# A change to a kernel

A Trainium2 kernel in raw Bass. Each change is traced through the code before it is run; then its result is given, and at the end why.

## The inputs

From the reference program:

~~~python
D_MODEL = 1024
BATCH = 1
SEQ = 1024
DEPTH = 2
A_HEADS = 4
A_HEAD_DIM = 64
A_WIDTH = A_HEADS * 2 * A_HEAD_DIM
Q_BLOCK = 128
B_WIDTH = 512
B_GROUPS = 4
B_GROUP_DIM = B_WIDTH // B_GROUPS
B_CHUNK = 128
C_HEADS = 8
C_HEAD_DIM = 64
C_WIDTH = C_HEADS * C_HEAD_DIM
C_PATTERNS = ((128, 1), (512, 4), (2048, 16))
C_BLOCK = 128
N_BRANCH = 3
BRANCH_WIDTH = 512
IN_COLS = 4 * A_WIDTH + 3 * B_WIDTH + 4 * C_WIDTH + N_BRANCH * D_MODEL
ROPE_THETA = 500000.0
ROPE_FRAC = 4
EPS = 1e-6
N_META = 16
D_MIX = 1024
FOURIER_HEADS = 4
FOURIER_HEAD_DIM = 64
D_FOURIER = FOURIER_HEADS * FOURIER_HEAD_DIM
POOL_WINDOWS = (2, 4, 8, 16)
N_POOL_GROUPS = 4
POOL_GROUP_DIM = 64
D_POOL = N_POOL_GROUPS * POOL_GROUP_DIM
MLA_HEADS = 4
QK_NOPE_DIM = 128
QK_ROPE_DIM = 64
V_HEAD_DIM = 128
D_ATTN = MLA_HEADS * V_HEAD_DIM
Q_LORA_RANK = 384
KV_LORA_RANK = 256
ROPE_THETA_2 = 10000.0
QUERY_BLOCK = 128
NORM_EPS = 1e-6
_drawn_inputs = setup_inputs
def setup_inputs(seed=0):
    out = dict(first_inputs(seed))
    for name, value in second_inputs(seed + 1).items():
        if name != "x":
            out[name + "_2"] = value
    return out
def setup_inputs(seed=0):
    import zlib
    import numpy as np
    out = dict(_drawn_inputs(seed))
    spreads = {}
    factors = {'lam_q1': 2.75,
     'lam_k1': 3.082,
     'lam_q2': 3.207,
     'subln_g': 4.276,
     'sgu_ln_g': 7.336,
     'sgu_ln_b': 8.0,
     'norm_w_2': 4.424,
     'pool_scale_2': 8.0,
     'q_norm_w_2': 8.0,
     'kv_norm_w_2': 8.0,
     'final_norm_w_2': 2.832}
    for name, (base, spread) in spreads.items():
        noise = np.random.default_rng([zlib.crc32(name.encode()), seed]).standard_normal(out[name].shape)
        drawn = base * np.exp(spread * noise) if base else spread * noise
        out[name] = __import__('jax').numpy.asarray(drawn.astype(out[name].dtype))
    for name, factor in factors.items():
        out[name] = (out[name] * factor).astype(out[name].dtype)
    return out
~~~

## The kernel

This version passes the check below. Parts that the changes do not touch are left out, as marked.

~~~python
import math
from contextlib import ExitStack
import numpy as np
import concourse.bass as bass
from concourse import mybir
F32 = mybir.dt.float32
F32R = mybir.dt.float32r
I32 = mybir.dt.int32
ALU = mybir.AluOpType
ACT = mybir.ActivationFunctionType
AX = mybir.AxisListType
P = 128
D = 1024
S = 1024
META = 16
L2 = S + META
# ... lines 17 to 31 left out
       "cq": 3584, "ck": 4096, "cv": 4608, "cz": 5120, "gl": 5632}
# ... lines 33 to 40 stand in the diff
LP = 640
COL2 = {"f": 0, "fg": 256, "p": 512, "pg": 768, "cq": 1024, "ckv": 1408, "kr": 1664, "ag": 1728}
def width(key):
    return {"uq": 384, "uk": 256, "uv": 256}.get(key[0], 1024) if key[0] != "dft" else KC[key[2]][1] * (3 if key[3] == 0 else 2)
NR = 3
# ... lines 46 to 57 left out
def memory(nc, t):
    m = Memory()
    m.nc, m.t = nc, t
    def at(name, off, shape, dt=F32):
        return at_offset(m, name, off, shape, dt)
    o = 16512
    h0 = o
# ... lines 65 to 68 left out
    m.Y = (at("Yhi", o, [P, 4, L2], F32R), at("Ylo", o + 16640, [P, 4, L2], F32R))
# ... lines 70 to 81 left out
    m.vec = at("vec", o, [P, 128])
    o += 512
    m.st = at("st", o, [P, 192])
    o += 768
    free0 = o
    m.pj = [nc.alloc_psum_tensor(f"pj{i}", (P, 512), F32) for i in range(2)]
    m.pS = nc.alloc_psum_tensor("pS", (P, 2048), F32)
    m.pt = nc.alloc_psum_tensor("pt", (P, 512), F32)
    m.po = nc.alloc_psum_tensor("po", (P, 512), F32)
# ... lines 91 to 113 left out
    m.ntmp = [at(f"ntmp1{i}", o + 8192 + 2048 * i, [P, 512]) for i in range(4)]
# ... lines 115 to 126 left out
    m.YA = (at("YAhi", h0, [P, 4, L2], F32R), at("YAlo", h0 + 16640, [P, 4, L2], F32R))
    o = h0 + 33280
    m.qn = (at("qnhi", o, [P, L2], F32R), at("qnlo", o + 4160, [P, L2], F32R)); o += 8320
    m.qr = (at("qrhi", o, [P, L2], F32R), at("qrlo", o + 4160, [P, L2], F32R)); o += 8320
# ... lines 131 to 137 stand in the diff
    s2 = o
# ... lines 139 to 148 stand in the diff
    m.z = (at("zhi", o + 8320, [P, L2], F32R), at("zlo", o + 12480, [P, L2], F32R)); o += 20480
# ... lines 150 to 156 stand in the diff
    m.fc = [at(f"fc{i}", o + 512 * i, [P, P]) for i in range(6)]; o += 3072
# ... lines 158 to 162 left out
    m.QN = (at("QNhi", o, [P, 3, L2], F32R), at("QNlo", o + 12480, [P, 3, L2], F32R))
# ... lines 164 to 170 stand in the diff
    m.SGa = at("SGa", o, [P, 352]); o += 1408
    m.ob2 = at("ob2", o, [P, P]); o += 512
    m.V2 = [v0, at("V21", o, [P, 9, P])]
    o = r2
# ... lines 175 to 187 stand in the diff
        self.nc, self.ctx, self.known = nc, ctx, known
# ... lines 189 to 193 left out
    def add(self, name, step):
        self.counts[name] = self.counts.get(name, 0) + step
        return self.counts[name]
# ... lines 197 to 200 left out
    def wait_ge(self, event):
        told = self.signals.known.get(event)
        if told is None:
            return
        name, value, source, place = told
        if self.met.get(source, 0) < place:
            self.met[source] = place
            self.e.wait_ge(self.signals.sem(name), value)
    def tick(self, name, *which):
        sem = SHARED.get(name, name)
        value = self.signals.add(sem, 1)
        self.place += 1
        self.newest = (sem, value, self.name, self.place)
        self.signals.events[(name, *which)] = self.newest
        return self.signals.sem(sem), 1
    def landing(self, name, *event):
        value = self.signals.add(name, 16)
        self.signals.events[event] = (name, value, name, value)
        return self.signals.sem(name), 16
# ... lines 220 to 222 left out
class Unit(dict):
    def __getattr__(self, name):
        return self.get(name)
def chunk(make, key, tiles, **more):
    box = {}
    return [Unit(kind="proj", make=make, key=key, box=box, i=i, t0=t0, n=n, ends=i == len(tiles) - 1, **more)
            for i, (t0, n) in enumerate(tiles)]
class Order:
    def __init__(self):
        self.units, self.weights, self.upto = [], [], []
        self.bank, self.bank_free = 0, [None, None]
# ... lines 234 to 245 left out
        return self.add(Unit(kind=kind, **more))
    def add(self, u):
        u["id"] = len(self.units)
        self.units.append(u)
        if "ph" not in u:
            u["ph"] = self.ph
        if u.opens:
            u.box["c"] = self.weight(u, u.key, u.ahead)
        if u.box is not None:
            u["c"] = u.box["c"]
        if u.banked:
            u["bank"], u["free"] = self.take()
        if u.sets:
            u.sets(u)
        if u.emptied:
            self.bank_free[u.bank] = (u.emptied, u.id)
        if u.and_then:
            self.add(u.and_then)
        return u
    def run(self, units):
        for u in units:
            self.add(u)
    def fill(self, n=1):
        for _ in range(n):
# ... lines 270 to 273 left out
        self.bank = 1 - b
        return b, self.bank_free[b]
    def weight(self, u, key, ahead=None):
# ... lines 277 to 287 left out
    def square(self, of, k, i, t0, n, ready, xo=0):
# ... lines 289 to 295 left out
    def rstd(self, of, accs, count, more=()):
# ... lines 297 to 303 left out
    def spread(self, u):
        out = []
        for g in range(0, len(u.tiles), 4):
            s = self.put("spread", of=u.of, sums=u.id, g=g, tiles=u.tiles[g:g + 4], banked=True, emptied="rs",
                         more=u.more, ph=u.ph)
# ... lines 309 to 320 stand in the diff
        return u, out
# ... lines 322 to 328 left out
        self.x_ready = [("x_in", k) for k in range(8)]
# ... lines 330 to 348 left out
        rs = self.spread(u)
        if l == 0:
            self.upto.append((self.put("first_weights"), NR - 1))
        u, self.h_ready = self.norm("1", 8, self.x_ready, [[rs[0]], [rs[1]]], 32 + 8 * l, [None] * 4, (2, 5))
# ... lines 353 to 399 left out
        def column(make, name, j, toks, emptied, ahead=None):
# ... lines 401 to 432 left out
        self.ytok = [[("lo", u.id, 3)], [("lo", u.id, 7)]]
# ... lines 434 to 440 left out
        box = {}
# ... lines 442 to 485 left out
        self.ytok = [[], []]
# ... lines 487 to 532 left out
        steps = [(j, qb) for j in range(4) for qb in range(8)]
# ... lines 534 to 536 left out
        of = dict(l=l, br=br, diff=diff)
# ... lines 538 to 624 left out
    def output1(self, l):
# ... lines 626 to 629 left out
        self.x_ready, self.restok = [], []
        for e in range(8):
# ... lines 632 to 634 left out
            for i, (t0, n) in enumerate(TC1):
                u = self.add(Unit(kind="proj", make="residual", key=("out1", l, e), box=box, of="H", K=8, koff=0, i=i, t0=t0, n=n,
                                  opens=i == 0, ends=i == 1, ready=self.h_ready[i], banked=True, emptied="residual",
# ... lines 638 to 645 left out
    def between(self):
        ph = self.phase()
        u = self.rstd("1", self.accs.values(), D)
        rs = self.spread(u)
# ... lines 650 to 655 left out
        self.x_ready = [("meta_in", k) for k in range(8)] + [("final1", 7)]
    def second_block(self):
        self.scores_free = []
        for l in range(DEPTH):
# ... lines 660 to 668 stand in the diff
            else:
# ... lines 670 to 676 left out
        rs = self.spread(u)
# ... lines 678 to 684 stand in the diff
        def key(n, j):
# ... lines 686 to 695 stand in the diff
        p_ready = []
# ... lines 697 to 703 stand in the diff
                self.pt_free = ("lo", u.id)
# ... lines 705 to 723 left out
        x = self.put("mark3").id
# ... lines 725 to 731 stand in the diff
            u["g_free"] = gt_free[u.g]
            gt_free[u.g] = ("lo", u.id)
            y2[u.i].append(("lo", u.id))
# ... lines 735 to 739 left out
        def gate_p(i, zs):
            u = self.in2("gate_p", key("pg", i), box={}, emptied="silu_p", sg_free=sg_free[:], ph3=ph3, l=l)
            self.run(u)
            for c, (t0, n) in enumerate(TC2):
                x = self.add(Unit(kind="pool_out", x=i, i=c, t0=t0, n=n, l=l, z_ready=zs, sg_ready=("silu_p", u[c].id),
                                  banked=True, sets=slot, emptied="pooled", y_free=self.y_free))
# ... lines 746 to 750 left out
        self.y2tok = y2
        self.phase()
# ... lines 753 to 794 stand in the diff
        s, rs = gates_beside(0, dict(of="q", accs=sums.values(), count=P * 3))
        self.qn_ready = normed("cq", 3, c_ready, rs, 76 + 3 * l)
        sums = {}
        freed = ("sums", s.id)
        for k in range(2):
            c_ready = latents("ckv", k, freed)
        more = [x for y in self.qn_ready for x in y]
# ... lines 802 to 822 stand in the diff
        p_free = [None, None]
        ob_free, yt_free, sg_free = [None], [None], [None]
        pt_free = [None]
        self.ya2 = []
        sg = {}
        steps = [(h, q) for h in range(4) for q in range(9)]
        def ready(name):
# ... lines 830 to 832 left out
        def rope_units(h, rel):
# ... lines 834 to 836 left out
            return self.in2("rope2", ("uq", l, 4 + h // 2), of="QN", K=3, ready=self.qn_ready, name="q", box={}, sets=sets,
                            emptied="cosine2", scale=-SCALE2, rel=rel)
# ... lines 839 to 896 left out
        for s, (h, q) in enumerate(steps):
# ... lines 898 to 906 left out
            if q == 7 and h < 3:
                rel = [("scores2", scored[s + 1].id)]
# ... lines 909 to 924 left out
    def output2(self, l):
        self.phase()
        self.squares_begin()
# ... lines 928 to 940 stand in the diff
            self.x_ready.append(("residual2", u.id))
            if l + 1 < DEPTH:
                x = self.put("residual2_out", e=e, ready=("residual2", u.id))
# ... lines 944 to 947 left out
def low_event(u, step):
    return ("low_pool" if u.steps[step][1] in u.pooled else "low", u.id, step)
def listed(x):
    return x if isinstance(x, list) else [x]
def tensor_program(pe, m, order):
# ... lines 953 to 963 left out
        w, ps = m.W[u.c % NR], m.pj[u.bank][:, 0:u.n]
# ... lines 965 to 983 left out
        for i, (t0, n) in enumerate(u.tiles):
# ... lines 985 to 991 left out
        for j, (t0, n) in enumerate(u.tiles):
# ... lines 993 to 1072 left out
        bank = m.pt if u.lt % 2 else m.po
# ... lines 1074 to 1102 left out
        ps = m.pj[u.bank][:, 0:u.n]
# ... lines 1104 to 1110 left out
    def values_in(u):
        w, ps = m.W[u.c % NR], m.pj[u.bank]
# ... lines 1113 to 1117 left out
        for i, (t0, n) in enumerate(u.tiles):
# ... lines 1119 to 1125 left out
        if u.ends:
            pe.mark("wused", u.c)
    def scores2(u):
# ... lines 1129 to 1135 stand in the diff
                for a, b in PASSES:
                    x = pe.e.matmul(out, q[a][rows, u.q0:u.q0 + u.nq], k[b][rows, t0:t0 + n], start=i == 0, stop=i == 5)
                    i += 1
        x.then_inc(*pe.tick("scores2", u.id))
    def turns2(u):
        nq = u.nq
        for f, b, free in u.pieces:
            pe.wait_ge(("exp2", u.soft))
# ... lines 1144 to 1152 left out
        for i, (t0, n) in list(enumerate(KT))[f:f + 4]:
# ... lines 1154 to 1172 left out
        if u.kind in parts:
            parts[u.kind](u)
def scalar_program(act, m, order):
    st = m.st
    def phase(u):
        act.mark("at", "act", u.p)
    def phase_met(u):
        for x in u.ph:
            act.wait_ge(x)
    def hi(dst, src, *which, scale=1.0):
        act.e.activation(dst, src, ACT.Copy, scale=scale).then_inc(*act.tick("hi", *which))
    def square(u):
# ... lines 1185 to 1190 left out
        dst = acc[:, u.t0:u.t0 + u.n] if u.k == 0 else sq[u.slot][:, 0:u.n]
        act.e.activation(dst, src, ACT.Square).then_inc(*act.tick("square", u.id))
    def spread(u):
        dst = m.RS if u.of == "1" else m.RS2 if u.of == "2" else m.RSq
        t0, n = u.tiles[0][0], sum(x for _, x in u.tiles)
        act.wait_ge(("spread", u.id))
        for x in u.ph + u.more:
            act.wait_ge(x)
# ... lines 1199 to 1205 stand in the diff
            act.wait_ge(("scaled", u.id, step))
            act.e.activation(dst[:, k, t0:t0 + n], tmps[step % len(tmps)][:, 0:n], ACT.Copy).then_inc(
                *act.tick("rounded", u.id, step))
# ... lines 1209 to 1218 left out
    def gelu(u):
        a, b, ps = m.bt[u.a], m.bt[u.b], m.pj[u.bank][:, 0:u.n]
# ... lines 1221 to 1256 left out
        dst = m.QQ if u.name == "q" else m.KK
        t1, c = m.tmp[1], slice(u.t0, u.t0 + u.n)
# ... lines 1259 to 1311 left out
        col, po = u.col, m.po
# ... lines 1313 to 1333 left out
    def between(u):
        acc = [m.acc2, m.RS2]
        for k in range(8):
# ... lines 1337 to 1341 left out
            dst = acc[k] if k < 2 else m.xr2[k % 2]
            act.e.activation(dst[:, :], m.X[:, k, :], ACT.Square).then_inc(*act.tick("square", u.id, k))
    def f_copy(u):
        act.wait_ge(("proj", u.id))
        phase_met(u)
        act.e.activation(m.Fx[u.x][:, u.t0:u.t0 + u.n], m.pj[u.bank][:, 0:u.n], ACT.Copy).then_inc(*act.tick("f_copy", u.id))
    def p_copy(u):
        act.wait_ge(("proj", u.id))
        phase_met(u)
# ... lines 1351 to 1366 stand in the diff
            act.wait_ge(x)
        act.e.activation(m.SG[:, u.t0:u.t0 + u.n], m.pj[u.bank][:, 0:u.n], ACT.Tanh, scale=0.5).then_inc(*act.tick("tanh", u.id))
    def latent(u):
        ps = m.pj[u.bank][:, 0:u.n]
        t = slice(u.t0, u.t0 + u.n)
        act.wait_ge(("proj", u.id))
# ... lines 1373 to 1387 stand in the diff
        for i, j in ((0, 32), (32, 0), (64, 96), (96, 64)):
            act.e.activation(sw[i:i + 32, 0:n], ps[j:j + 32, :], ACT.Copy).then_inc(*act.tick("swapped", u.id, i))
# ... lines 1390 to 1396 stand in the diff
        for x in u.rel:
# ... lines 1398 to 1403 left out
    def proj(u):
        if u.make in makes:
# ... lines 1406 to 1437 left out
    def unfold(u):
        for i in range(2):
# ... lines 1440 to 1442 left out
            act.e.activation(m.osb[i][:, 0:u.n], m.pS[:, 1024 + 512 * i:1024 + 512 * i + u.n], ACT.Copy).then_inc(
                *act.tick("odd_out", u.id, i))
    def pool_out(u):
# ... lines 1446 to 1452 stand in the diff
        act.wait_ge(u.rel)
        phase_met(u)
        last = u.tiles[-1][1]
        for g0, gn, n in [(0, 3, 116)] if last == 116 else [(0, 2, 116), (2, 1, last)]:
            act.e.activation(m.V2[u.h % 2][0:n, 3 * u.j + g0:3 * u.j + g0 + gn, :],
                             ps[0:n, g0 * P:(g0 + gn) * P].rearrange("p (a b) -> p a b", a=gn), ACT.Copy).then_inc(
                *act.tick("v2_out", u.id, g0))
        act.mark("v2_out", u.id)
    def soft2(u):
        nq, col = u.nq, u.col
# ... lines 1463 to 1471 stand in the diff
                return
            src = (m.pt if b is None else m.pj[b])[0:116, 0:464].rearrange("p (a b) -> p a b", a=4)[:, :, 0:u.nq]
# ... lines 1474 to 1476 left out
            act.e.activation(m.PT2[0:116, f:f + 4, 0:u.nq], src, ACT.Copy).then_inc(*act.tick("pt2_out", u.id, f))
    def values2_rest(u):
        nq, col = u.nq, u.col
# ... lines 1480 to 1496 left out
        if u.kind in parts:
            parts[u.kind](u)
def vector_program(dve, m, order):
    st, vec = m.st, m.vec
    STT = dve.e.scalar_tensor_tensor
    TT = dve.e.tensor_tensor
# ... lines 1503 to 1505 left out
    def phase_met(u):
        for x in u.ph:
            dve.wait_ge(x)
    def lo(dst, src, upper, *which, scale=None):
        if scale is None:
            TT(dst, src, upper.bitcast(F32), ALU.subtract).then_inc(*dve.tick("lo", *which))
        else:
            STT(out=dst, in0=src, scalar=scale, in1=upper.bitcast(F32), op0=ALU.mult, op1=ALU.subtract).then_inc(
                *dve.tick("lo", *which))
# ... lines 1515 to 1523 left out
    def sums(u):
# ... lines 1525 to 1529 left out
        for i, (n, a, b) in enumerate(u.parts):
            TS(st[0:n, a:b], m.po[0:n, a:b], 1.0 / u.count, EPS, ALU.mult, ALU.add).then_inc(*dve.tick("mean", u.id, i))
        for i in range(len(u.parts)):
            dve.wait_ge(("power", u.id, i))
        for i, (t0, n) in enumerate(u.tiles):
            TS(diag[0:n, i, 0:n], m.ident[0:n, 0:n], st[0:n, 16 + i:17 + i], None, ALU.mult).then_inc(
# ... lines 1536 to 1542 stand in the diff
            dve.wait_ge(y)
        for step in range(len(u.steps) + 1):
            i = step % len(tmps)
            if step < len(u.steps):
                c, k = u.steps[step]
                t0, n = u.tcs[c]
                for y in u.rs[c]:
                    dve.wait_ge(y)
                if step < len(tmps):
                    free = u.tmp_free[i]
                    for y in free if isinstance(free, list) else [free]:
                        dve.wait_ge(y)
                else:
                    dve.wait_ge(low_event(u, step - len(tmps)))
                rs = {"1": m.RS, "2": m.RS2}.get(u.of, m.RSq)
                STT(out=tmps[i][:, 0:n], in0=x[:, k, t0:t0 + n], scalar=vec[:, u.gain + k:u.gain + k + 1],
                    in1=rs[:, t0:t0 + n], op0=ALU.mult, op1=ALU.mult).then_inc(*dve.tick("scaled", u.id, step))
            if step > 0:
                c, k = u.steps[step - 1]
                t0, n = u.tcs[c]
                if k not in u.pooled:
                    dve.wait_ge(("rounded", u.id, step - 1))
                    dve.wait_ge(("scaled", u.id, step - 1))
                    TT(dst[1][:, k, t0:t0 + n], tmps[(step - 1) % len(tmps)][:, 0:n],
                       dst[0][:, k, t0:t0 + n].bitcast(F32), ALU.subtract).then_inc(*dve.tick("low", u.id, step - 1))
# ... lines 1568 to 1637 left out
        a, b, ps = m.bt[u.a], m.bt[u.b], m.pj[u.bank][:, 0:u.n]
        dst = m.VT if u.make == "gelu_v" else m.U
# ... lines 1640 to 1646 left out
        STT(out=dst[:, u.j, u.t0:u.t0 + u.n], in0=b[:, :], scalar=1.0, in1=ps, op0=ALU.add, op1=ALU.mult).then_inc(
            *dve.tick("gelu", u.id))
# ... lines 1649 to 1651 left out
        STT(out=a[:, :], in0=a[:, :], scalar=1.0, in1=m.pj[u.bank][:, 0:u.n], op0=ALU.add, op1=ALU.mult).then_inc(
            *dve.tick("gate_u", u.id))
# ... lines 1654 to 1657 left out
        STT(out=m.Z[:, u.t0:u.t0 + u.n], in0=m.tmp[2][:, :], scalar=1.0, in1=m.pj[u.bank][:, 0:u.n], op0=ALU.add,
            op1=ALU.mult).then_inc(*dve.tick("silu_z", u.id))
    def qk(u):
        ps, sw, t1 = m.pj[u.bank][:, 0:u.n], m.tmp[0], m.tmp[1]
# ... lines 1662 to 1671 left out
        STT(out=t1[:, :], in0=ps, scalar=u.scale, in1=m.cos[:, c], op0=ALU.mult, op1=ALU.mult).then_inc(
            *dve.tick("cosine", u.id))
# ... lines 1674 to 1677 left out
        STT(out=t1[:, :], in0=sw[:, :], scalar=u.scale, in1=t1[:, :], op0=ALU.mult, op1=ALU.add).then_inc(
            *dve.tick("rotated", u.id))
# ... lines 1680 to 1694 left out
        STT(out=m.H[1][:, x.d, t], in0=mb[:, t], scalar=0.5, in1=m.H[0][:, x.d, t].bitcast(F32), op0=ALU.mult,
            op1=ALU.subtract).then_inc(*dve.tick("hlow", x.id))
    def merge(u):
        ps, th, mb = m.pj[u.bank][:, 0:u.n], m.TH[u.d % 4], m.Mb[u.d % 4]
# ... lines 1699 to 1709 left out
        STT(out=mt[:, :], in0=th[:, t], scalar=1.0, in1=ps, op0=ALU.add, op1=ALU.mult).then_inc(*dve.tick("gated", u.id))
# ... lines 1711 to 1769 left out
        col = u.col
# ... lines 1771 to 1799 left out
        gain = vec[:, u.gain:u.gain + 1] if u.diff else 0.5
# ... lines 1801 to 1804 left out
        STT(out=yt[:, c:c + P], in0=m.pt[:, 0:P], scalar=gain, in1=m.Z[:, u.qb * P:u.qb * P + P], op0=ALU.mult,
            op1=ALU.mult).then_inc(*dve.tick("y_out", u.id))
# ... lines 1807 to 1813 left out
    def between(u):
# ... lines 1815 to 1817 left out
        def add(k):
            i = int(k in (3, 5))
            if i:
                return
            dve.wait_ge(("square", u.id, k))
            dve.wait_ge(("acc", {2: None, 4: 2, 6: 4, 7: 6}[k]) if k > 2 else ("square", u.id, 0))
            TT(acc[0][:, :], acc[0][:, :], m.xr2[k % 2][:, :], ALU.add).then_inc(*dve.tick("acc", k))
# ... lines 1825 to 1830 left out
        dve.wait_ge(("acc", 7))
# ... lines 1832 to 1846 stand in the diff
        STT(out=m.SG[:, t], in0=m.SG[:, t], scalar=1.0, in1=m.pj[u.bank][:, 0:u.n], op0=ALU.add, op1=ALU.mult).then_inc(
            *dve.tick("silu_p", u.id))
    def latent(u):
        if u.k:
# ... lines 1851 to 1882 stand in the diff
        for x in u.rel:
# ... lines 1884 to 1886 left out
    def residual2(u):
        t = slice(u.t0, u.t0 + u.n)
        dve.wait_ge(("proj", u.id))
# ... lines 1890 to 1895 left out
    def proj(u):
        if u.make in makes:
# ... lines 1898 to 1936 left out
        STT(out=s[r, 8:1048], in0=s[r, 8:1048], scalar=1.0 / c, in1=px[r, 8:1048], op0=ALU.mult, op1=ALU.subtract).then_inc(
            *dve.tick("window", u.id, x))
# ... lines 1939 to 1957 left out
    def unfold(u):
        n, k0 = u.n, u.k0
        for i in range(2):
# ... lines 1961 to 1965 left out
            TT(m.Fy[:, i, k0:k0 + nn], even[:, 0:nn], ob[:, 0:nn], ALU.add).then_inc(*dve.tick("unfolded", u.id, i))
# ... lines 1967 to 1970 left out
            TT(m.Fy[:, i, a0:a0 + b - a], back, ob[:, b - 1:a - 1 if a else None:-1], ALU.subtract).then_inc(
                *dve.tick("unfold", u.id, i))
# ... lines 1973 to 1992 stand in the diff
        n = KT[8][1]
# ... lines 1994 to 1996 left out
        dve.e.tensor_copy(m.PT2[0:n, 8:9, 0:u.nq], bank[0:n, 0:116].rearrange("p (a b) -> p a b", a=1)[:, :, 0:u.nq]).then_inc(
# ... lines 1998 to 2005 stand in the diff
        dve.wait_ge(u.sg_ready)
        dve.wait_ge(u.yt_free)
        phase_met(u)
        TT(yt[:, a:a + u.nq], m.pt[:, 0:u.nq], m.SGa[:, a:a + u.nq], ALU.mult).then_inc(*dve.tick("y2_out", u.id))
        if u.q % 3 == 2:
            t = slice(u.c0, u.c0 + u.w)
            dve.wait_ge(("hi", u.id))
# ... lines 2013 to 2026 left out
        if u.kind in parts:
            parts[u.kind](u)
def gpsimd_program(pool, m, order):
    st, vec = m.st, m.vec
    TT = pool.e.tensor_tensor
    def phase(u):
        pool.mark("at", "pool", u.p)
    def load(c):
# ... lines 2035 to 2040 left out
        TT(lower, stage, upper.bitcast(F32), ALU.subtract).then_inc(*pool.tick("wlo", c))
    def sums(u):
        for i, (n, a, b) in enumerate(u.parts):
            pool.wait_ge(("mean", u.id, len(u.parts) - 1))
# ... lines 2045 to 2051 stand in the diff
                t0, n = u.tcs[c]
                pool.wait_ge(("rounded", u.id, step))
                TT(dst[1][:, k, t0:t0 + n], tmps[step % len(tmps)][:, 0:n], dst[0][:, k, t0:t0 + n].bitcast(F32),
                   ALU.subtract).then_inc(*pool.tick("low_pool", u.id, step))
# ... lines 2056 to 2070 left out
    def values(u):
        if u.diff:
            col = u.col
# ... lines 2074 to 2078 left out
    def between(u):
        acc = [m.acc2, m.RS2]
        for k in (3, 5):
            pool.wait_ge(("square", u.id, k))
            pool.wait_ge(("square", u.id, 1) if k == 3 else ("acc", 3))
            TT(acc[1][:, :], acc[1][:, :], m.xr2[k % 2][:, :], ALU.add).then_inc(*pool.tick("acc_pool", k))
            pool.mark("acc", k)
    def proj(u):
        t = slice(u.t0, u.t0 + u.n)
        if u.make == "gate_u":
            pool.wait_ge(("gate_u", u.id))
# ... lines 2090 to 2099 stand in the diff
        for x in m.PX:
            for a in (0, 1048):
                pool.e.memset(x[:, a:a + 8], 0.0).then_inc(*pool.tick("padded", u.l))
    def level(u, step, dst, src, before, after, a, b):
        TT(dst[:, a:b], src[:, a - before:b - before], src[:, a + after:b + after], ALU.add).then_inc(
# ... lines 2105 to 2125 left out
        if u.kind in parts:
            parts[u.kind](u)
def sync_program(sp, m, order):
    t = m.t
    START = sp.e.dma_start
    def phase_met(u):
        for x in u.ph:
            sp.wait_ge(x)
# ... lines 2134 to 2171 left out
    def merge_out(u):
        i = u.d % 4
        sp.wait_ge(u.ready)
        START(t["merged"][u.d, :, :], m.Mb[i][:, :]).then_inc(*sp.landing(f"s{i}", "mb_out", u.id))
    def proj(u):
        c = slice(u.t0, u.t0 + u.n)
        if u.make == "gate_later":
            sp.wait_ge(("gate_later", u.id))
# ... lines 2180 to 2186 stand in the diff
        phase_met(u)
        START(m.xr[u.ring][:, :], t["xres" if u.l else "xT"][u.e, :, :]).then_inc(*sp.landing(f"r{u.ring}", "res_in", u.id))
    def residual_out(u):
        sp.wait_ge(u.ready)
        START(t["xres"][u.e, :, :], m.X[:, u.e, 0:S]).then_inc(*sp.landing(f"t{u.e % 2}", "res_out", u.id))
# ... lines 2192 to 2237 left out
        if u.kind in parts and u.kind != "first_weights":
# ... lines 2239 to 2265 left out
    vec = np.zeros((P, 128), np.float32)
# ... lines 2267 to 2272 left out
    rel = q - (np.arange(S)[None, :] - 896)
# ... lines 2274 to 2296 left out
    rope = np.stack([np.concatenate([cos] * 4), np.concatenate([-sin, sin] * 2)]).astype(np.float32)
# ... lines 2298 to 2315 left out
    for i, key in enumerate(order):
# ... lines 2317 to 2333 left out
        elif key[0] in ("uk", "uv"):
# ... lines 2335 to 2345 left out
    vec = c["c_vec"]
# ... lines 2347 to 2387 left out
~~~

## The check

Each version is built for the chip and then run in the instruction-level simulator with its race detector on. The run must end, and the outputs must be finite and agree with the reference within bounds. A version can fail by a data race, a semaphore race, a deadlock, NaN or inf, wrong values, a read of memory that it has not written, or a refusal by the build. The simulator fills memory that was never written with NaN and refuses most reads of bytes that still belong to an earlier tile.

## Change 1, to the kernel above

~~~diff
--- before.py
+++ after.py
@@ -33,8 +33,8 @@
 HALF = L2 // 2
 NF = HALF + 2
 TC1 = [(0, 512), (512, 512)]
-TCN = [(0, 520), (520, 520)]
-TC2 = [(0, 260), (260, 260), (520, 260), (780, 260)]
+TC2 = [(0, 348), (348, 348), (696, 344)]
+TS2 = [(0, 348), (348, 348), (692, 348)]
 T1 = [(i * P, P) for i in range(8)]
 KT = [(i * 116, min(116, L2 - i * 116)) for i in range(9)]
 KC = [(0, 262), (262, 260)]
@@ -131,7 +131,8 @@
     m.kn = (at("knhi", o, [P, L2], F32R), at("knlo", o + 4160, [P, L2], F32R)); o += 8320
     v0 = at("V20", o, [P, 9, P]); o += 4608
     m.yt2 = at("yt2", o, [P, 352]); o += 1408
-    m.rt = [at(f"rt{i}", o + 1056 * i, [P, 260]) for i in range(2)]
+    m.rt = at("rt", o, [P, 348])
+    m.qrt = at("qrt", h0 + 33280 + 12480, [P, L2])
     o = free0
     m.cos2 = at("cos2", o, [P, L2]); o += 4160
     m.sin2 = at("sin2", o, [P, L2]); o += 4160
@@ -139,10 +140,10 @@
     m.X2 = at("X2", o, [P, 8, L2]); o += 33280
     m.xr2 = [at(f"xr2{i}", o + 4160 * i, [P, L2]) for i in range(2)]; o += 8320
     m.acc2 = at("acc2", o, [P, L2]); o += 4160
-    m.sq2 = [at(f"sq2{i}", o + 1056 * i, [P, 260]) for i in range(2)]; o += 2112
+    m.sq2 = [at(f"sq2{i}", o + 1408 * i, [P, 348]) for i in range(2)]; o += 2816
     m.RS2 = at("RS2", o, [P, L2]); o += 4160
     m.diag2 = at("diag2", o, [P, 9, 116]); o += 4192
-    m.nt2 = [at(f"nt2{i}", o + 2080 * i, [P, 520]) for i in range(3)]; o += 6240
+    m.nt2 = [at(f"nt2{i}", o + 1408 * i, [P, 348]) for i in range(4)]; o += 5632
     o = s2
     m.fe = (at("fehi", o, [P, 2, 2, LP], F32R), at("felo", o + 10240, [P, 2, 2, LP], F32R))
     m.Fy = at("Fy", o, [P, 2, L2])
@@ -150,7 +151,7 @@
     m.A = (at("Ahi", o, [P, 5, 512], F32R), at("Alo", o + 10240, [P, 5, 512], F32R))
     m.SG = at("SG", o, [P, L2])
     m.A0 = [at(f"A0{i}", o + 4224 * i, [P, 2, 520]) for i in range(2)]
-    m.gt = [at(f"gt{i}", o + 4160 + 1056 * i, [P, 260]) for i in range(6)]; o += 20480
+    m.gt = [at(f"gt{i}", o + 4160 + 1408 * i, [P, 348]) for i in range(6)]; o += 20480
     m.PX = [at(f"PX{i}", o + 4224 * i, [P, 1056]) for i in range(2)]; o += 8448
     m.Fx = [at(f"Fx{i}", o + 4224 * i, [P, L2]) for i in range(2)]
     m.lv = [at(f"lv{i}", o + 4224 * i, [P, 1056]) for i in range(2)]; o += 8448
@@ -164,7 +165,8 @@
     m.CQ = at("CQ", o + 12480, [P, 3, L2]); o += 24960
     m.KN = (at("KNhi", o, [P, 2, L2], F32R), at("KNlo", o + 8320, [P, 2, L2], F32R))
     m.CK = at("CK", o + 8320, [P, 2, L2]); o += 16640
-    m.KR = (at("KRhi", o, [P, L2], F32R), at("KRlo", o + 4160, [P, L2], F32R)); o += 8320
+    m.KR = (at("KRhi", o, [P, L2], F32R), at("KRlo", o + 4160, [P, L2], F32R))
+    m.krt = at("krt", o + 4160, [P, L2]); o += 8320
     r2 = o
     m.P2 = [at(f"P2{i}", o + 4160 * i, [P, L2]) for i in range(2)]; o += 8320
     m.PT2 = at("PT2", o, [P, 9, 116]); o += 4192
@@ -175,13 +177,12 @@
     m.RSq = at("RSq", o, [P, L2]); o += 4160
     m.dgq = at("dgq", o, [P, 9, 116]); o += 4192
     m.accq = at("accq", o, [P, L2]); o += 4160
-    m.qw = [at(f"qw{i}", o + 2112 * i, [P, 520]) for i in range(2)]
-    m.qt = [at(f"qt{i}", o + 1056 * i, [P, 260]) for i in range(6)]; o += 6336
+    m.qt = [at(f"qt{i}", o + 1408 * i, [P, 348]) for i in range(5)]; o += 7040
     m.by_name = {"H": m.H, "H2": m.H2, "Y": m.Y, "QN": m.QN, "KN": m.KN}
     return m
 SHARED = {"ln_stats": "ln_out", "ln_mean": "ln_out", "ln_var": "ln_out", "edge": "pooled_z", "window": "pooled_z",
           "zeroes": "lo", "folded": "lo", "gelu_poly": "gelu", "gelu_in": "gelu", "shuffled": "rotated", "sine": "rotated",
-          "cosine": "rotated", "cosine2": "rotated2", "sine2": "rotated2", "lambda": "subtracted", "o_mean": "subtracted",
+          "cosine": "rotated", "cosine2": "rotated2", "sine2": "rotated2", "exp2a": "exp2", "total2": "inverse2", "lambda": "subtracted", "o_mean": "subtracted",
           "accs": "acc", "o_power": "o_scale", "gained": "shifted", "acc_pool": "level", "qk_hi2": "qk_hi", "gelu_sq": "gelu_tanh"}
 class Signals:
     def __init__(self, nc, ctx, known):
@@ -309,12 +310,12 @@
             out.append(("rs", s.id))
         return out
     def norm(self, of, K, x_ready, rs, gain, tmp_free, pooled):
-        tcs = TC1 if of == "1" else TCN
+        tcs = TC1 if of == "1" else TC2
         u = self.put("norm", of=of, K=K, x_ready=list(x_ready), rs=rs, gain=gain, tmp_free=tmp_free, pooled=pooled,
                      tcs=tcs)
-        u["steps"] = [(c, k) for c in range(2) for k in range(K)]
+        u["steps"] = [(c, k) for c in range(len(tcs)) for k in range(K)]
         out = []
-        for c in range(2):
+        for c in range(len(tcs)):
             mine = [(s, k) for s, (cc, k) in enumerate(u.steps) if cc == c]
             out.append([low_event(u, max(s for s, k in mine if (k in pooled) == b))
                         for b in (False, True) if any((k in pooled) == b for s, k in mine)])
@@ -660,9 +661,8 @@
             self.phase()
             u = self.rstd("2", self.accs.values(), D)
             rs = self.spread(u)
-            u, ready = self.norm("2", 8, self.x_ready, [rs[0:2], rs], 60 + 8 * l, [None] * 3, (2, 5))
+            u, self.h_ready = self.norm("2", 8, self.x_ready, [rs[0:1], rs[0:2], rs], 60 + 8 * l, [None] * 4, (2, 5))
             u["x"] = "X2" if l else "X"
-            self.h_ready = [ready[c // 2] for c in range(4)]
             self.phase()
             if l == 0:
                 self.y_free = self.ph + self.restok
@@ -678,7 +678,7 @@
         self.put("last", rs=rs, x_ready=self.x_ready)
     def in2(self, make, key, of="H2", K=8, ready=None, **more):
         ready = self.h_ready if ready is None else ready
-        return [Unit(kind="proj", make=make, key=key, of=of, K=K, koff=0, i=i, t0=t0, n=n, opens=i == 0, ends=i == 3,
+        return [Unit(kind="proj", make=make, key=key, of=of, K=K, koff=0, i=i, t0=t0, n=n, opens=i == 0, ends=i == 2,
                      ready=ready[i], banked=True, **more) for i, (t0, n) in enumerate(TC2)]
     def fourier_pool(self, l):
         ph = self.ph
@@ -686,10 +686,10 @@
             return ("in2", l, COL2[n] + j * P)
         self.put("small_in", l=l)
         f = [self.in2("f_copy", key("f", i), x=i, box={}, emptied="f_copy", ahead=NR - 1 - i) for i in range(2)]
-        for c in range(4):
+        for c in range(3):
             self.add(f[0][c])
             self.add(f[1][c])
-        f_ready = [("f_copy", f[i][3].id) for i in range(2)]
+        f_ready = [("f_copy", f[i][2].id) for i in range(2)]
         u = self.put("gmix", l=l, po_free=self.po_free)
         g_ready = self.po_free = ("lo", u.id)
         fold = self.put("fold", l=l, f_ready=f_ready).id
@@ -697,7 +697,7 @@
         for i in range(2):
             p = self.in2("p_copy", key("p", i), x=i, box={}, emptied="p_copy")
             self.run(p)
-            p_ready.append(("p_copy", p[3].id))
+            p_ready.append(("p_copy", p[2].id))
         for lt in range(5):
             u = self.put("amix", lt=lt, folded=("lo", fold, 5), g_ready=g_ready, free=self.pt_free if lt % 2 else self.po_free)
             if lt % 2:
@@ -725,7 +725,7 @@
         ph3 = [("mark3", "pe", x), ("mark3", "dve", x)]
         gt_free = [None] * 6
         self.gn2 = 0
-        y2 = [[] for _ in range(4)]
+        y2 = [[] for _ in range(3)]
         def slot(u):
             u["g"] = self.gn2 % 6
             self.gn2 += 1
@@ -753,42 +753,42 @@
     def latent(self, l):
         def key(n, j):
             return ("in2", l, COL2[n] + j * P)
-        qt_free = [None] * 4
-        self.nq = 0
+        qt_free = [None] * 3
+        self.nq = self.ng = 0
         sums = {}
         def latents(name, k, freed):
             def sets(u):
                 u["chain"] = sums.get(u.i)
                 sums[u.i] = ("c_square", u.id)
                 if k:
-                    u["g"] = self.nq % 4
+                    u["g"] = self.nq % 3
                     self.nq += 1
                     u["g_free"] = qt_free[u.g]
                     sums[u.i] = qt_free[u.g] = ("c_added", u.id)
             u = self.in2("latent", key(name, k), name=name, k=k, box={}, sets=sets, emptied="c_square", freed=freed)
             self.run(u)
-            return ("c_copy", u[3].id)
+            return ("c_copy", u[2].id)
         stored = [None, None]
         def gate(j):
             def sets(u):
-                u["slot"] = u.i % 2
+                u["slot"] = self.ng % 2
+                self.ng += 1
                 u["slot_free"] = stored[u.slot]
                 stored[u.slot] = ("ag_out", u.id)
             return self.in2("gate_a", key("ag", j), j=j, box={}, sets=sets, emptied="silu_a")
         def normed(name, K, c_ready, rs, gain):
-            u, ready = self.norm(name, K, [c_ready], [rs[0:2], rs], gain,
-                                 [[qt_free[0], qt_free[1]], [qt_free[2], qt_free[3]]], (2,))
+            u, ready = self.norm(name, K, [c_ready], [rs[0:1], rs[0:2], rs], gain, qt_free[:], (2,))
             n = len(u.steps)
-            for i in range(4):
-                qt_free[i] = low_event(u, max(s for s in range(n) if s % 2 == i // 2))
-            return [ready[c // 2] for c in range(4)]
+            for i in range(3):
+                qt_free[i] = low_event(u, max(s for s in range(n) if s % 3 == i))
+            return ready
         def gates_beside(j, u):
             g = gate(j)
             self.add(g[0])
             s = self.rstd(**u)
-            self.run(g[1:3])
+            self.add(g[1])
             rs = self.spread(s)
-            self.add(g[3])
+            self.add(g[2])
             return s, rs
         for k in range(3):
             c_ready = latents("cq", k, None)
@@ -802,21 +802,20 @@
         s, rs = gates_beside(1, dict(of="q", accs=sums.values(), count=P * 2, more=more))
         self.kn_ready = normed("ckv", 2, c_ready, rs, 82 + 2 * l)
         self.run(gate(2))
-        self.rope = {"kr": [qt_free[0], qt_free[1]]}
+        self.rope = {"kr": qt_free[0]}
         u = self.in2("rope2", ("kr2", l), name="kr", box={}, sets=self.rotate("kr"), emptied="cosine2", scale=1.0, rel=[])
         self.run(u)
-        self.kr_ready = ("lo", u[3].id)
+        self.kr_ready = ("lo", u[2].id)
         self.run(gate(3))
         self.phase()
         self.ph = self.ph + stored
     def rotate(self, name):
         def sets(u):
-            box = self.rope[name]
-            u["sw_free"], u["t1_free"] = box
-            box[0], box[1] = ("rotated2", u.id), ("lo", u.id)
+            u["sw_free"] = self.rope[name]
+            self.rope[name] = ("rotated2", u.id)
         return sets
     def attention2(self, l):
-        self.rope["q"] = [None, None]
+        self.rope["q"] = None
         tok = {"qn": None, "kn": None, "qr": None}
         vtok = [None, None]
         v_free = [None, None]
@@ -928,13 +927,13 @@
         ring_free = [None, None]
         self.x_ready = []
         restok = []
-        ytok = [self.y2tok[c] + self.ya2 for c in range(4)]
+        ytok = [self.y2tok[c] + self.ya2 for c in range(3)]
         for e in range(8):
             r = self.put("residual2_in", l=l, e=e, ring=e % 2, ring_free=ring_free[e % 2], stored=self.resready[e])
             box = {}
             for i, (t0, n) in enumerate(TC2):
                 u = self.add(Unit(kind="proj", make="residual2", key=("out2", l, e), box=box, of="Y2", K=8, koff=0, i=i, t0=t0, n=n,
-                                  opens=i == 0, ends=i == 3, ready=ytok[i], banked=True, emptied="residual2", e=e,
+                                  opens=i == 0, ends=i == 2, ready=ytok[i], banked=True, emptied="residual2", e=e,
                                   res_in=("res2_in", r.id)))
                 self.square("2", e, i, t0, n, ("residual2", u.id))
             ring_free[e % 2] = ("residual2", u.id)
@@ -1129,7 +1128,7 @@
         r = ROWS[u.h % 2]
         for x in u.free + u.ready:
             pe.wait_ge(x)
-        for c, (t0, n) in enumerate(TC2):
+        for c, (t0, n) in enumerate(TS2):
             out = m.pS[0:u.nq, 512 * c:512 * c + n]
             i = 0
             for q, k, rows in ((m.qn, m.kn, slice(0, P)), (m.qr, m.KR, r)):
@@ -1199,7 +1198,7 @@
         act.e.activation(dst[:, t0:t0 + n], m.pj[u.bank][:, 0:n], ACT.Copy).then_inc(*act.tick("rs", u.id))
     def norm(u):
         phase_met(u)
-        tmps = {"1": m.ntmp, "2": m.nt2}.get(u.of, m.qw)
+        tmps = {"1": m.ntmp, "2": m.nt2}.get(u.of, m.qt[0:3])
         dst = {"1": m.H, "2": m.H2, "cq": m.QN, "ckv": m.KN}[u.of][0]
         for step, (c, k) in enumerate(u.steps):
             t0, n = u.tcs[c]
@@ -1351,16 +1350,16 @@
         act.e.activation(m.PX[u.x][:, 8 + u.t0:8 + u.t0 + u.n], m.pj[u.bank][:, 0:u.n], ACT.Copy).then_inc(
             *act.tick("p_copy", u.id))
     def gate_f(u):
-        w = m.gt[u.g]
+        w = m.gt[u.g][:, 0:u.n]
         act.wait_ge(("proj", u.id))
         act.wait_ge(u.g_free)
         for x in u.ph3:
             act.wait_ge(x)
-        act.e.activation(w[:, :], m.pj[u.bank][:, 0:u.n], ACT.Tanh, scale=0.5).then_inc(*act.tick("tanh", u.id))
+        act.e.activation(w, m.pj[u.bank][:, 0:u.n], ACT.Tanh, scale=0.5).then_inc(*act.tick("tanh", u.id))
         act.wait_ge(("gated_f", u.id))
         for x in u.y_free:
             act.wait_ge(x)
-        hi(m.Y[0][:, u.x, u.t0:u.t0 + u.n], w[:, :], u.id, scale=0.5)
+        hi(m.Y[0][:, u.x, u.t0:u.t0 + u.n], w, u.id, scale=0.5)
     def gate_p(u):
         act.wait_ge(("proj", u.id))
         for x in u.sg_free + u.ph3:
@@ -1373,15 +1372,15 @@
         phase_met(u)
         act.e.activation((m.CQ if u.name == "cq" else m.CK)[:, u.k, t], ps, ACT.Copy).then_inc(*act.tick("c_copy", u.id))
         act.wait_ge(u.g_free if u.k else u.freed)
-        act.e.activation(m.qt[u.g][:, :] if u.k else m.accq[:, t], ps, ACT.Square).then_inc(*act.tick("c_square", u.id))
+        act.e.activation(m.qt[u.g][:, 0:u.n] if u.k else m.accq[:, t], ps, ACT.Square).then_inc(*act.tick("c_square", u.id))
     def gate_a(u):
         act.wait_ge(("proj", u.id))
         act.wait_ge(u.slot_free)
         phase_met(u)
-        act.e.activation(m.qt[4 + u.slot][:, :], m.pj[u.bank][:, 0:u.n], ACT.Tanh, scale=0.5).then_inc(*act.tick("tanh", u.id))
+        act.e.activation(m.qt[3 + u.slot][:, 0:u.n], m.pj[u.bank][:, 0:u.n], ACT.Tanh, scale=0.5).then_inc(*act.tick("tanh", u.id))
     def rope2(u):
         ps, n = m.pj[u.bank][:, 0:u.n], u.n
-        sw, t1, dst = (m.qt[0], m.qt[1], m.KR) if u.name == "kr" else (m.rt[0], m.rt[1], m.qr)
+        sw, t1, dst = (m.qt[0], m.krt, m.KR) if u.name == "kr" else (m.rt, m.qrt, m.qr)
         act.wait_ge(("proj", u.id))
         act.wait_ge(u.sw_free)
         phase_met(u)
@@ -1390,7 +1389,7 @@
         act.wait_ge(("rotated2", u.id))
         for x in u.rel:
             act.wait_ge(x)
-        hi(dst[0][:, u.t0:u.t0 + n], t1[:, 0:n], u.id)
+        hi(dst[0][:, u.t0:u.t0 + n], t1[:, u.t0:u.t0 + n], u.id)
     def pair(u):
         dst = m.qn if u.name == "qn" else m.kn
         act.wait_ge(("proj", u.id))
@@ -1446,7 +1445,7 @@
         act.wait_ge(("pooled", u.id))
         for x in u.y_free:
             act.wait_ge(x)
-        hi(m.Y[0][:, 2 + u.x, u.t0:u.t0 + u.n], m.gt[u.g][:, :], u.id, scale=0.5)
+        hi(m.Y[0][:, 2 + u.x, u.t0:u.t0 + u.n], m.gt[u.g][:, 0:u.n], u.id, scale=0.5)
     def values_in(u):
         ps = m.pj[u.bank]
         act.wait_ge(("v2", u.id))
@@ -1463,9 +1462,12 @@
         act.wait_ge(("least", u.id))
         act.wait_ge(u.p_free)
         phase_met(u)
-        act.e.activation(m.P2[u.s % 2][0:nq, :].rearrange("p (c n) -> p c n", c=4),
-                         m.pS[0:nq, :].rearrange("p (c n) -> p c n", c=4)[:, :, 0:260], ACT.Exp, bias=st[0:nq, col:col + 1],
-                         scale=-1.0, accum_out=st[0:nq, col + 1:col + 2]).then_inc(*act.tick("exp2", u.id))
+        p = m.P2[u.s % 2]
+        act.e.activation(p[0:nq, 0:696].rearrange("p (c n) -> p c n", c=2),
+                         m.pS[0:nq, 0:1024].rearrange("p (c n) -> p c n", c=2)[:, :, 0:348], ACT.Exp, bias=st[0:nq, col:col + 1],
+                         scale=-1.0, accum_out=st[0:nq, col + 1:col + 2]).then_inc(*act.tick("exp2a", u.id))
+        act.e.activation(p[0:nq, 696:L2], m.pS[0:nq, 1028:1372], ACT.Exp, bias=st[0:nq, col:col + 1], scale=-1.0,
+                         accum_out=st[0:nq, col + 3:col + 4]).then_inc(*act.tick("exp2", u.id))
     def turns2(u):
         for f, b, free in u.pieces:
             if f == 8:
@@ -1536,7 +1538,7 @@
                 *dve.tick("diag", u.id, i))
     def norm(u):
         x = {"1": m.X, "2": m.X2 if u.x == "X2" else m.X, "cq": m.CQ, "ckv": m.CK}[u.of]
-        tmps = {"1": m.ntmp, "2": m.nt2}.get(u.of, m.qw)
+        tmps = {"1": m.ntmp, "2": m.nt2}.get(u.of, m.qt[0:3])
         dst = {"1": m.H, "2": m.H2, "cq": m.QN, "ckv": m.KN}[u.of]
         phase_met(u)
         for y in u.x_ready:
@@ -1832,15 +1834,15 @@
         dve.wait_ge(("acc", 5))
         TT(acc[0][:, :], acc[0][:, :], acc[1][:, :], ALU.add).then_inc(*dve.tick("accs", u.id))
     def gate_f(u):
-        w, t = m.gt[u.g], slice(u.t0, u.t0 + u.n)
+        w, t = m.gt[u.g][:, 0:u.n], slice(u.t0, u.t0 + u.n)
         dve.wait_ge(("tanh", u.id))
-        STT(out=w[:, :], in0=w[:, :], scalar=1.0, in1=m.pj[u.bank][:, 0:u.n], op0=ALU.add, op1=ALU.mult).then_inc(
+        STT(out=w, in0=w, scalar=1.0, in1=m.pj[u.bank][:, 0:u.n], op0=ALU.add, op1=ALU.mult).then_inc(
             *dve.tick("silu2", u.id))
         dve.wait_ge(("hi", u.id))
         dve.wait_ge(("gated_f", u.id))
         for x in u.y_free:
             dve.wait_ge(x)
-        lo(m.Y[1][:, u.x, t], w[:, :], m.Y[0][:, u.x, t], u.id, scale=0.5)
+        lo(m.Y[1][:, u.x, t], w, m.Y[0][:, u.x, t], u.id, scale=0.5)
     def gate_p(u):
         t = slice(u.t0, u.t0 + u.n)
         dve.wait_ge(("tanh", u.id))
@@ -1851,32 +1853,31 @@
             t = slice(u.t0, u.t0 + u.n)
             dve.wait_ge(("c_square", u.id))
             dve.wait_ge(u.chain)
-            TT(m.accq[:, t], m.accq[:, t], m.qt[u.g][:, :], ALU.add).then_inc(*dve.tick("c_added", u.id))
+            TT(m.accq[:, t], m.accq[:, t], m.qt[u.g][:, 0:u.n], ALU.add).then_inc(*dve.tick("c_added", u.id))
     def gate_a(u):
-        w = m.qt[4 + u.slot]
+        w = m.qt[3 + u.slot][:, 0:u.n]
         dve.wait_ge(("tanh", u.id))
-        STT(out=w[:, :], in0=w[:, :], scalar=1.0, in1=m.pj[u.bank][:, 0:u.n], op0=ALU.add, op1=ALU.mult).then_inc(
+        STT(out=w, in0=w, scalar=1.0, in1=m.pj[u.bank][:, 0:u.n], op0=ALU.add, op1=ALU.mult).then_inc(
             *dve.tick("silu_a", u.id))
     def rope2(u):
         ps, n, t = m.pj[u.bank][:, 0:u.n], u.n, slice(u.t0, u.t0 + u.n)
-        sw, t1, dst = (m.qt[0], m.qt[1], m.KR) if u.name == "kr" else (m.rt[0], m.rt[1], m.qr)
+        sw, t1, dst = (m.qt[0], m.krt, m.KR) if u.name == "kr" else (m.rt, m.qrt, m.qr)
         dve.wait_ge(("proj", u.id))
         dve.wait_ge(("swapped", u.id, 96))
-        dve.wait_ge(u.t1_free)
         dve.wait_ge(("rope_in",))
-        phase_met(u)
-        STT(out=t1[:, 0:n], in0=ps, scalar=u.scale, in1=m.cos2[:, t], op0=ALU.mult, op1=ALU.mult).then_inc(
+        for x in u.rel:
+            dve.wait_ge(x)
+        phase_met(u)
+        STT(out=t1[:, t], in0=ps, scalar=u.scale, in1=m.cos2[:, t], op0=ALU.mult, op1=ALU.mult).then_inc(
             *dve.tick("cosine2", u.id))
         TT(sw[:, 0:n], sw[:, 0:n], m.sin2[:, t], ALU.mult).then_inc(*dve.tick("sine2", u.id))
         dve.wait_ge(("cosine2", u.id))
         dve.wait_ge(("sine2", u.id))
-        STT(out=t1[:, 0:n], in0=sw[:, 0:n], scalar=u.scale, in1=t1[:, 0:n], op0=ALU.mult, op1=ALU.add).then_inc(
+        STT(out=t1[:, t], in0=sw[:, 0:n], scalar=u.scale, in1=t1[:, t], op0=ALU.mult, op1=ALU.add).then_inc(
             *dve.tick("rotated2", u.id))
         dve.wait_ge(("hi", u.id))
         dve.wait_ge(("rotated2", u.id))
-        for x in u.rel:
-            dve.wait_ge(x)
-        lo(dst[1][:, t], t1[:, 0:n], dst[0][:, t], u.id)
+        lo(dst[1][:, t], t1[:, t], dst[0][:, t], u.id)
     def pair(u):
         dst, t = m.qn if u.name == "qn" else m.kn, slice(u.t0, u.t0 + u.n)
         dve.wait_ge(("hi", u.id))
@@ -1973,20 +1974,20 @@
     def mark3(u):
         dve.mark("mark3", "dve", u.id)
     def pool_out(u):
-        w, t = m.gt[u.g], slice(u.t0, u.t0 + u.n)
+        w, t = m.gt[u.g][:, 0:u.n], slice(u.t0, u.t0 + u.n)
         dve.wait_ge(("pmix", u.id))
         dve.wait_ge(u.sg_ready)
         dve.wait_ge(u.g_free)
-        STT(out=w[:, :], in0=m.pj[u.bank][:, 0:u.n], scalar=vec[:, 86 + 2 * u.l + u.x:87 + 2 * u.l + u.x], in1=m.SG[:, t],
+        STT(out=w, in0=m.pj[u.bank][:, 0:u.n], scalar=vec[:, 86 + 2 * u.l + u.x:87 + 2 * u.l + u.x], in1=m.SG[:, t],
             op0=ALU.mult, op1=ALU.mult).then_inc(*dve.tick("pooled", u.id))
         dve.wait_ge(("hi", u.id))
         dve.wait_ge(("pooled", u.id))
         for x in u.y_free:
             dve.wait_ge(x)
-        lo(m.Y[1][:, 2 + u.x, t], w[:, :], m.Y[0][:, 2 + u.x, t], u.id, scale=0.5)
+        lo(m.Y[1][:, 2 + u.x, t], w, m.Y[0][:, 2 + u.x, t], u.id, scale=0.5)
     def soft2(u):
         dve.wait_ge(("scores2", u.scores))
-        dve.e.tensor_reduce(st[0:u.nq, u.col:u.col + 1], m.pS[0:u.nq, :].rearrange("p (c n) -> p c n", c=4)[:, :, 0:260],
+        dve.e.tensor_reduce(st[0:u.nq, u.col:u.col + 1], m.pS[0:u.nq, 0:1536].rearrange("p (c n) -> p c n", c=3)[:, :, 0:348],
                             AX.XY, ALU.min).then_inc(*dve.tick("least", u.id))
     def turned_last(u):
         bank = m.pj[u.bank]
@@ -1998,8 +1999,11 @@
             *dve.tick("pt2_last", u.of))
     def values2_rest(u):
         dve.wait_ge(("exp2", u.soft))
-        dve.e.reciprocal(st[0:u.nq, u.col + 2:u.col + 3], st[0:u.nq, u.col + 1:u.col + 2]).then_inc(
-            *dve.tick("inverse2", u.id))
+        col = u.col
+        TT(st[0:u.nq, col + 1:col + 2], st[0:u.nq, col + 1:col + 2], st[0:u.nq, col + 3:col + 4], ALU.add).then_inc(
+            *dve.tick("total2", u.id))
+        dve.wait_ge(("total2", u.id))
+        dve.e.reciprocal(st[0:u.nq, col + 2:col + 3], st[0:u.nq, col + 1:col + 2]).then_inc(*dve.tick("inverse2", u.id))
     def finish2(u):
         yt, a = m.yt2, u.q0 - u.c0
         dve.wait_ge(("o2_turned", u.id))
@@ -2045,7 +2049,7 @@
             pool.wait_ge(("const_in",))
             TT(st[0:n, 16 + a:16 + b], st[0:n, a:b], vec[0:n, 0:b - a], ALU.pow).then_inc(*pool.tick("power", u.id, i))
     def norm(u):
-        tmps = {"1": m.ntmp, "2": m.nt2}.get(u.of, m.qw)
+        tmps = {"1": m.ntmp, "2": m.nt2}.get(u.of, m.qt[0:3])
         dst = {"1": m.H, "2": m.H2, "cq": m.QN, "ckv": m.KN}[u.of]
         for step, (c, k) in enumerate(u.steps):
             if k in u.pooled:
@@ -2090,10 +2094,10 @@
             pool.wait_ge(u.u_ready)
             TT(m.U[:, u.j, t], m.U[:, u.j, t], m.bt[u.a][:, :], ALU.mult).then_inc(*pool.tick("gated_u", u.id))
         elif u.make == "gate_f":
-            w = m.gt[u.g]
+            w = m.gt[u.g][:, 0:u.n]
             pool.wait_ge(("silu2", u.id))
             pool.wait_ge(u.fy_ready)
-            TT(w[:, :], w[:, :], m.Fy[:, u.x, t], ALU.mult).then_inc(*pool.tick("gated_f", u.id))
+            TT(w, w, m.Fy[:, u.x, t], ALU.mult).then_inc(*pool.tick("gated_f", u.id))
     def small_in(u):
         for x in u.ph:
             pool.wait_ge(x)
@@ -2180,7 +2184,7 @@
             START(t["gates"][u.key[1], u.n2, u.d, :, c], m.tmp[2][:, :]).then_inc(*sp.landing("gs", "gate_out", u.id))
         elif u.make == "gate_a":
             sp.wait_ge(("silu_a", u.id))
-            START(t["agate"][u.j, :, c], m.qt[4 + u.slot][:, :]).then_inc(*sp.landing(f"g{u.slot}", "ag_out", u.id))
+            START(t["agate"][u.j, :, c], m.qt[3 + u.slot][:, 0:u.n]).then_inc(*sp.landing(f"g{u.slot}", "ag_out", u.id))
     def residual_in(u):
         sp.wait_ge(u.ring_free)
         sp.wait_ge(u.stored)
~~~

### Trace

1. Hunks in order.
- TC2 becomes 348/348/344. TS2 is added for scores. TCN goes.
- Memory: `rt` is one tile, `qrt` lies on `qrlo`, `krt` lies on `KRlo`. `sq2`, `nt2` (3 to 4), `gt` (6) and `qt` (6 to 5) are resized. `qw` goes.
- SHARED gains exp2a on exp2 and total2 on inverse2.
- `norm`, `second_block`, `in2`, `fourier_pool` and `latent` use three chunks. Gate slots count with `self.ng`.
- `rotate` keeps one token. `output2` uses three chunks. `scores2` loops over TS2.
- Tile slices `0:u.n` appear on ScalarE, VectorE, GpSimd and sync. `rope2` has `rel` moved up on the Vector side.
- `soft2` does two exponentials with `col+1` and `col+3`. `values2_rest` adds them.

2. Chunk coverage. 348+348+344 = 1040 = L2. Each fits one pj bank (348*4 = 1392 of 2048 bytes). TS2 ends at 692+348 = 1040.

3. Scores. Chunk c goes to `m.pS[0:u.nq, 512*c:...]`, so banks 0, 1, 2 each receive columns 0..347. Bank 2 column 0 is key 692, so key 696 sits at 1024+4 = 1028. The second exponential reads `1028:1372`, 344 columns, into `p[696:1040]`. The first reads two banks of 348 into `p[0:696]`. Are keys 692..695 counted twice in the sum? No: columns 1024..1027 are skipped. The minimum sees them twice, harmlessly. The reduce reads 3 x 348 columns, all written. Bank 3 is neither written nor read here.

4. Semaphores of the pair. exp2a takes value v, exp2 v+1, both from ScalarE, whose queue is strict FIFO per the Trainium skill (its page on PSUM). A wait for ("exp2", id) asks for v+1, so `turns2` and the Vector side see both halves. The next scores' waits are in left-out `free` construction, but its event name is unchanged and is now on the later instruction.

5. Row sums. ScalarE writes `col+1` and `col+3`. `values2_rest` waits exp2, adds into `col+1`, waits `("total2", u.id)`, then takes the reciprocal. The same-engine read-after-write has its semaphore, which the Trainium skill's VectorE page requires. Both increments on inverse2 come from VectorE. Is `col+3` another step's column? The assignment of `u.col` is left out; the printed lines use only col..col+2 of one step, and nothing printed collides. This stays open as a risk.

6. `rs` for norm. KT groups of four cover 0..464, 464..928, 928..1040. Chunk 0 (to 348) waits rs[0:1]; chunk 1 (to 696) waits rs[0:2]; chunk 2 waits all. Covered.

7. Norm temporaries. With `qt[0:3]`, cq has 9 steps. Step 0..2 wait `qt_free`; step 3 waits low_event(0); step 5 has k=2 and waits low_event(2), a low_pool event; step 8 waits low_event(5). The final tokens are steps 6, 7, 8, with 8 on the pool. `low_event` picks the right semaphore. ckv has 6 steps, last tokens 3, 4, 5, all plain low. For nt2 there are four tiles and `[None] * 4`. Widths are at most 348. CQ lies exactly on QNlo and CK on KNlo; each low write lands on the bytes its own scaled step has already read, at any chunk width.

8. Latent squares. k=1: g = 0, 1, 2; k=2: 0, 1, 2 again, with `u["g_free"]` the c_added of k=1. For ckv k=1 the tokens are the low events of steps 6..8, so ScalarE cannot overwrite a tile still read. `accq` at k=0 waits `freed`. `u[2]` is the last chunk.

9. Gates. Twelve chunks per layer, three per gate: slots by `self.ng % 2` run 0,1,0 / 1,0,1 and so on. With `u.i % 2` chunks 2 and next 0 would both use slot 0, still tokened, so the counter is only a rotation. Tiles are `qt[3]` and `qt[4]`, disjoint from norm's 0..2. The store on `g{slot}` waits silu_a, and the next tanh waits the previous landing, so one DMA at a time is in flight per semaphore. `self.ph + stored` covers the last two. In `gates_beside`, g[0], g[1], g[2] are each added once.

10. rope2 for kr. sw is `qt[0]`, first write waits `qt_free[0]`, the last low event on that tile; later writes wait the previous rotated2. t1 is krt = KRlo, each chunk in its own columns. cosine2, then the in-place sum, then ScalarE reads t1 for hi, then lo overwrites the same elements after `dve.wait_ge(("hi", u.id))`. Only the same element is read and written. Both start at o+4160.

11. rope2 for q. Is qrt on qrlo? qr starts at h0+33280+8320, lo 4160 later: h0+45760; qrt is h0+33280+12480 = h0+45760. It matches. Now cosine2 writes qrlo early, while scores2 of the previous head pair may read it. `for x in u.rel: dve.wait_ge(x)` was moved before the first write, and rel names `scored[s + 1]`, at q = 7 the head's last query block (q = 8). That closes the write-after-read.

12. Could the moved wait deadlock? rel names a unit with an id already given, so it is earlier in every engine's order. PE's scores there do not need this rope unit. ScalarE's swap does not wait on rel, and its wait on rotated2 comes after its swaps and is on Vector work that waits only on earlier units and on this unit's own matmul, swaps and earlier Vector steps. The pj bank is released by cosine2, later than before but not cyclically. No cycle.

13. Does a matmul then read unrounded bytes? The last writer of qrlo and KRlo is lo through the F32R handle, as for QNlo over CQ. scores2 waits the lo tokens.

14. gt, 4160+6*1408 = 12608, inside the 20480 region of A. It reaches further into Alo; gate_f's tanh waits `ph3` (pe and dve marks), and pool_out waits `sg_ready`, behind a gate_p tanh that also waits ph3. Closed.

15. h0 region: 33280+3*8320+4608+1408 = 64256, rt ends at 65648, below the earlier 66368. The latent chain past r2 is 4160+4192+4160+7040 = 19552; the attention chain there is 8320+4192+1408+512+4608 = 19040. The peak may grow by 512 bytes. The absolute total cannot be formed, because lines 65 to 81 and 158 to 162 are left out. The X2 chain grows by 704-608 = 96.

16. Lists of length four. y2, ytok, h_ready and last-chunk ids are three long or index 2 wherever printed. Slices such as `m.sq2[...][:, 0:n]` hold 348. Uses in lines left out (the last norm, the pair units, `ready(name)`) cannot be judged.

17. Weighing. No printed line gives a fault. The riskiest new access is cosine2 writing into qrlo while earlier scores could be reading it, closed by the moved `for x in u.rel` on the Vector side. Remaining doubts are the unseen column pitch for `col+3`, 512 bytes of space and unseen indices. The forecast is that the version passes.

Verdict before the run: it passes the check (chance of passing: 80 in 100).

### Result

The version passed the check. It also gave the right result on a Trainium2 chip.

## Why change 1 passed

A near version failed with a data race:

~~~text
PsumBankConflict: PSUM bank conflict (core 0): DVE READ(pj1) and the earlier Activation READ(pj1) both use PSUM bank 1, partitions 0-31, and nothing orders them: the earlier instruction is Activation instruction #1609 and engine DVE is only synchronized with Activation instructions through #1607.
Prior Instruction I-32681 : ACT Activation out=[dt.float32@qt0_213_set+11136:[[348, 32], [1, 348]]] in=[dt.float32@pj1_set:[[512, 32], [1, 348]], 0, 1, 0] func=ActivationFunctionType.Copy  update:S[s_swapped]++1
[cut]
~~~

From that version to this one:

~~~diff
--- before.py
+++ after.py
@@ -1864,4 +1864,5 @@
         sw, t1, dst = (m.qt[0], m.krt, m.KR) if u.name == "kr" else (m.rt, m.qrt, m.qr)
         dve.wait_ge(("proj", u.id))
+        dve.wait_ge(("swapped", u.id, 96))
         dve.wait_ge(("rope_in",))
         for x in u.rel:
@@ -1870,5 +1871,4 @@
         STT(out=t1[:, t], in0=ps, scalar=u.scale, in1=m.cos2[:, t], op0=ALU.mult, op1=ALU.mult).then_inc(
             *dve.tick("cosine2", u.id))
-        dve.wait_ge(("swapped", u.id, 96))
         TT(sw[:, 0:n], sw[:, 0:n], m.sin2[:, t], ALU.mult).then_inc(*dve.tick("sine2", u.id))
         dve.wait_ge(("cosine2", u.id))
~~~

The place that could most easily break is the `pj` bank in `rope2`, which two engines read. ScalarE copies `ps` in four swaps, and the Vector engine's cosine2 reads the same `ps`. Both wait on `("proj", u.id)`, which orders each after the matmul but not against the other. The passing version puts `dve.wait_ge(("swapped", u.id, 96))` before the cosine2 STT. ScalarE's queue is strict FIFO and 96 is the last swap, so all four reads of the bank are over before cosine2 starts.

The near version had that wait after cosine2, just before the sine2 TT. That protected `sw`, but not the bank. Its message names a DVE READ(pj1) and an Activation READ(pj1) on bank 1, partitions 0-31, with Activation instruction #1609 against synchronization through #1607. The output offset 11136 is 32 rows of 348, so the Activation is the swap that writes `sw[32:64]` from partitions 0-31. `qt0` marks the kr unit. The DVE instruction is not named; likely it is cosine2.

The deciding rule is in the Trainium skill's PSUM page and in the message: two engines may not use one bank and quadrant at once, read against read included. The order comes from the code's wait. The chip run of the passing version gave the right result; the near version on a chip is not run.

The trace in hindsight. The trace never examined the shared PSUM read in `rope2`. Steps 10 to 12 cover `sw`, `krt`, `qrt` and the moved `rel` wait, and step 17 ranks the `qrlo` write as riskiest. The outcome was reached without the line that the near run tests.

Step 5 is false in "the printed lines use only col..col+2": `soft2` and `values2_rest` print `col+3`. Step 15 is false in "below the earlier 66368": the second old `rt` tile ended at 64256+1056+1040 = 66352.

Steps 4, 5, 13, 15 and 16 leaned on left-out lines. The pass settles that space sufficed and that `col+3` and the unseen indices did no harm that the check detects.

To carry over. When waits are moved or removed around a PSUM tile that ScalarE and VectorE both read, check that a wait orders the two reads before the second one starts, since a wait placed only for the SBUF result leaves the bank unguarded.
